# A change to a kernel

A Trainium2 kernel in Tile for eight cores. Each change is traced through the code before it is run; then its result is given, and at the end why.

## The inputs

From the reference program:

~~~python
D_MODEL = 1024
BATCH = 1
SEQ = 1024
DEPTH = 1
N_META = 16
CHUNK = 64
GDN_HEADS = 8
GDN_DK = 128
GDN_DV = 128
GDN_CONV = 4
RET_HEADS = 4
RET_DK = 256
RET_DV = 256
D_FF = 2816
FFN_CONV = 3
ROPE_BASE = 10000.0
EPS = 1e-6
GDN_QK = GDN_HEADS * GDN_DK
GDN_V = GDN_HEADS * GDN_DV
RET_QK = RET_HEADS * RET_DK
RET_V = RET_HEADS * RET_DV
IN_WIDTHS = (GDN_QK, GDN_QK, GDN_V, GDN_V, GDN_HEADS, GDN_HEADS,
             RET_QK, RET_QK, RET_V, RET_V, D_MODEL, D_MODEL)
D_IN = sum(IN_WIDTHS)
SPLIT_IDX = tuple(int(i) for i in np.cumsum(IN_WIDTHS)[:-1])
kernel_name = 'hybrid_gdn_retention_convffn_meta'
_drawn_inputs = setup_float32
def setup_float32(seed: int = 0) -> dict:
    key = jax.random.key(0)
    ks = jax.random.split(key, 16)
    f32 = jnp.float32
    nrm = lambda k, shape, s: jax.random.normal(k, shape, f32) * s
    dt = jnp.exp(jax.random.uniform(ks[6], (DEPTH, GDN_HEADS), f32, math.log(1e-3), math.log(1e-1)))
    return {
        'x': nrm(ks[0], (BATCH, SEQ, D_MODEL), 1.0),
        'meta': nrm(ks[1], (N_META, D_MODEL), 1.0),
        'norm1': 1.0 + nrm(ks[2], (DEPTH, D_MODEL), 0.02),
        'w_in': nrm(ks[3], (DEPTH, D_MODEL, D_IN), D_MODEL ** -0.5),
        'gdn_conv_w': nrm(ks[4], (DEPTH, GDN_CONV, 2 * GDN_QK + GDN_V), GDN_CONV ** -0.5),
        'gdn_a_log': jnp.log(jax.random.uniform(ks[5], (DEPTH, GDN_HEADS), f32, 1.0, 16.0)),
        'gdn_dt_bias': dt + jnp.log(-jnp.expm1(-dt)),
        'gdn_norm': 1.0 + nrm(ks[7], (DEPTH, GDN_DV), 0.02),
        'w_out': nrm(ks[8], (DEPTH, D_MODEL, D_MODEL), D_MODEL ** -0.5),
        'norm2': 1.0 + nrm(ks[9], (DEPTH, D_MODEL), 0.02),
        'w_ffn_up': nrm(ks[10], (DEPTH, D_MODEL, 2 * D_FF), D_MODEL ** -0.5),
        'ffn_conv_w': nrm(ks[11], (DEPTH, FFN_CONV, 2 * D_FF), FFN_CONV ** -0.5),
        'ffn_conv_b': nrm(ks[12], (DEPTH, 2 * D_FF), 0.02),
        'w_ffn_down': nrm(ks[13], (DEPTH, D_FF, D_MODEL), D_FF ** -0.5),
        'norm_f': 1.0 + nrm(ks[14], (D_MODEL,), 0.02),
    }
def setup_float32(seed=0):
    import zlib
    import numpy as np
    out = dict(_drawn_inputs(seed))
    spreads = {}
    factors = {'norm1': 3.116, 'gdn_norm': 8.0, 'norm2': 10.973, 'ffn_conv_b': 22.117, 'norm_f': 23.601}
    for name, (base, spread) in spreads.items():
        noise = np.random.default_rng([zlib.crc32(name.encode()), seed]).standard_normal(out[name].shape)
        drawn = base * np.exp(spread * noise) if base else spread * noise
        out[name] = __import__('jax').numpy.asarray(drawn.astype(out[name].dtype))
    for name, factor in factors.items():
        out[name] = (out[name] * factor).astype(out[name].dtype)
    return out
def setup_inputs():
    return {k: jnp.asarray(v).astype(jnp.bfloat16) for k, v in setup_float32(0).items()}
~~~

## The kernel

This version passes the check below. Parts that the changes do not touch are left out, as marked.

~~~python
import ml_dtypes
import numpy as np
import concourse.bass as bass
from concourse import mybir
from concourse.kernels.custom_comms.mesh import (
    tile_mesh_allgather_device,
    tile_mesh_alltoall_device,
)
BF = mybir.dt.bfloat16
F32 = mybir.dt.float32
AF = mybir.ActivationFunctionType
AL = mybir.AluOpType
AX = mybir.AxisListType
NPBF = ml_dtypes.bfloat16
NM = 16
L = 1040
HALF = 528
D = 1024
KT = 8
FF = 2816
NFF = 22
EPS = 1e-6
GROUPS = [list(range(8))]
def input_shard_spec():
    return {}
def chunk(n):
    return (0, NM) if n == 0 else (NM + 128 * (n - 1), 128)
def make_tables():
# ... lines 29 to 34 left out
    cb = np.stack([np.asarray(m, np.float32) for m in consts], 1).astype(NPBF)
# ... lines 36 to 39 left out
    pc = np.zeros((8, 128, 32), np.float64)
    mini = np.zeros((8, NM, NM), np.float32)
# ... lines 42 to 56 left out
        mini[core] = (ss <= cc) if hf == 0 else -1.0 * (ss > cc)
    return cb, rope, pc.astype(np.float32), mini.astype(NPBF)
def kernel(tc, ins, outs):
    nc = tc.nc
    V, S, G, T = nc.vector, nc.scalar, nc.gpsimd, nc.tensor
    out = outs[0][0]
    cb_np, rope_np, pc_np, mini_np = make_tables()
    cb_d = nc.inline_tensor(cb_np, name="cb_tab")
    rope_d = nc.inline_tensor(rope_np, name="rope_tab")
    pc_d = nc.inline_tensor(pc_np, name="pc_tab")
    mini_d = nc.inline_tensor(mini_np, name="mini_tab")
    pid = nc.partition_id()
    hf = pid % 2
    rh = pid // 2
    q4 = pid // 4
    x2 = ins["x"][0]
    wi = ins["w_in"][0].rearrange("(k p) c -> p k c", p=128)
    from contextlib import ExitStack
    es = ExitStack()
    with es:
        ps = es.enter_context(tc.tile_pool(name="ps", bufs=2, space=bass.MemoryType.PSUM))
        cst = es.enter_context(tc.tile_pool(name="cst", bufs=1))
        big = es.enter_context(tc.tile_pool(name="big", bufs=1))
        mh = cst.tile([128, 1], F32, name="mh")
        V.memset(mh[:], -0.5)
        def rsqrt_eps(o, i_):
            G.tensor_scalar(o, i_, EPS, 1.0, AL.add, AL.mult)
            G.tensor_tensor(o, o, mh[0:o.shape[0], :], AL.pow)
        NB = {"pp": 2, "pc": 4, "pr": 2}
        def pf(shape, nm, tag="pc"):
            return ps.tile(shape, F32, name=nm, tag=tag, bufs=NB[tag])
        def pb(shape, nm, tag="pc"):
            return ps.tile(shape, BF, name=nm, tag=tag, bufs=NB[tag])
        cb = cst.tile([128, 14, 128], BF, name="cb")
        nc.scalar.dma_start(out=cb[:, 0:4, :], in_=cb_d[:, 0:4, :])
        ident, tri, strl, ones = (cb[:, i, :] for i in range(4))
        mask2 = cb[:, 4:6, :]
        m1 = cb[:, 6:8, :]
        lmask = cb[:, 8:14, :]
        pc = cst.tile([128, 32], F32, name="pc")
        nc.scalar.dma_start(out=pc[:], in_=pc_d[bass.ds(pid, 1), :, :].rearrange("a p c -> p (a c)"))
        mini = cst.tile([NM, NM], BF, name="mini")
        nc.scalar.dma_start(out=mini[:], in_=mini_d[bass.ds(pid, 1), :, :].rearrange("a p c -> p (a c)"))
        eps = cst.tile([128, 1], F32, name="eps")
        V.memset(eps[:], EPS)
        stA = cst.tile([28, 128], BF, name="stA")
        nc.scalar.dma_start(out=stA[0:8, :], in_=ins["norm1"][0].rearrange("(k p) -> k p", p=128))
        nc.scalar.dma_start(out=stA[8:16, :], in_=ins["norm2"][0].rearrange("(k p) -> k p", p=128))
        for j in range(3):
            nc.scalar.dma_start(out=stA[16 + 4 * j:20 + 4 * j, :], in_=ins["gdn_conv_w"][0][:, bass.ds(pid * 128 + 1024 * j, 128)])
        psA = pb([128, 28], "psA", "pr")
        T.transpose(psA[:], stA[:], ident[0:28, 0:28])
        colA = cst.tile([128, 28], F32, name="colA")
        V.tensor_copy(colA[:], psA[:])
        n1, n2, cw = colA[:, 0:8], colA[:, 8:16], colA[:, 16:28]
        hd8 = cst.tile([128, 2, 8], BF, name="hd8")
        nc.scalar.dma_start(out=hd8[:, 0, :], in_=ins["gdn_a_log"][0].partition_broadcast(128))
        nc.scalar.dma_start(out=hd8[:, 1, :], in_=ins["gdn_dt_bias"][0].partition_broadcast(128))
        gnb = cst.tile([128, 128], BF, name="gnb")
        nc.scalar.dma_start(out=gnb[:], in_=ins["gdn_norm"][0].partition_broadcast(128))
        nfb = cst.tile([128, 1024], BF, name="nfb")
        stB = cst.tile([88, 2, 128], BF, name="stB")
        fcol = cst.tile([128, 4, 44], F32, name="fcol")
        hnT = big.tile([128, KT, L], BF, name="hnT", tag="H")
        xT = big.tile([128, KT, 130], BF, name="xT")
        recv = big.tile([128, 8, 390], BF, name="recv")
        NPRE = 2
        NPAIR = NFF // 2
        wup = ins["w_ffn_up"][0].rearrange("(k p) c -> p k c", p=128)
        wdn = ins["w_ffn_down"][0].rearrange("(k p) c -> p k c", p=128)
        ffw = {}
        def load_ff(pool, i):
            wu = pool.tile([128, KT, 2, 256], BF, name=f"wu{i}")
            wd = pool.tile([128, 2, D], BF, name=f"wd{i}")
            for h_ in range(2):
                c0 = h_ * FF + i * 256
                nc.sync.dma_start(out=wu[:, :, h_, :], in_=wup[:, :, c0:c0 + 256])
            nc.sync.dma_start(out=wd[:], in_=wdn[:, 2 * i:2 * i + 2, :])
            for e in range(2):
                ffw[2 * i + e] = (wu[:, :, :, e * 128:(e + 1) * 128], wd[:, e, :])
        pre = es.enter_context(tc.tile_pool(name="pre", bufs=1))
        mx = ExitStack()
        with mx:
            m = mx.enter_context(tc.tile_pool(name="mx", bufs=1))
            wk = mx.enter_context(tc.tile_pool(name="wk", bufs=2))
            wk1 = mx.enter_context(tc.tile_pool(name="wk1", bufs=1))
            w2p = mx.enter_context(tc.tile_pool(name="w2p", bufs=4))
            sx = ExitStack()
            xp = sx.enter_context(tc.tile_pool(name="xp", bufs=9))
            xq = sx.enter_context(tc.tile_pool(name="xq", bufs=2))
            wqk = w2p.tile([128, KT, 256], BF, name="wqk", tag="wr")
            wvt = w2p.tile([128, KT, 128], BF, name="wvt", tag="wr")
            wgt = w2p.tile([128, KT, 272], BF, name="wgt", tag="wr")
            wqkv = [wqk[:, :, 0:128], wqk[:, :, 128:256], wvt[:]]
            def load_x(i):
                t = xp.tile([128, D], BF, name="xt", tag="xt")
                if i == 0:
                    nc.sync.dma_start(out=t[0:NM, :], in_=ins["meta"][:, :])
                else:
                    nc.sync.dma_start(out=t[:], in_=x2[128 * (i - 1):128 * i, :])
                return t
            def norm_tile(i, t):
                c0, cn = chunk(i)
                sq = xp.tile([128, D], BF, name="sq", tag="sq", bufs=1)
                ms = xq.tile([128, 1], F32, name="ms", tag="ms")
                S.activation(sq[0:cn, :], t[0:cn, :], AF.Square, scale=1.0 / 32.0, accum_out=ms[0:cn, :])
                rs = xq.tile([128, 1], F32, name="rs", tag="rs")
                rsqrt_eps(rs[0:cn, :], ms[0:cn, :])
                xs = xq.tile([128, D], BF, name="xs", tag="xs")
                V.tensor_scalar(xs[0:cn, :], t[0:cn, :], rs[0:cn, :], None, AL.mult)
                pt = pb([128, KT, 128], "pt", "pr")
                for k in range(KT):
                    T.transpose(pt[:, k, 0:cn], xs[0:cn, k * 128:(k + 1) * 128], ident[0:cn, 0:cn])
                V.tensor_tensor(hnT[:, :, c0:c0 + cn], pt[:, :, 0:cn], n1.unsqueeze(2).to_broadcast([128, KT, cn]), AL.mult)
            offs = [0, 1024, 2048, 3072, 8208]
            xts = [load_x(i) for i in range(4)]
            for j, o in enumerate(offs[3:5]):
                nc.sync.dma_start(out=wgt[:, :, j * 128:(j + 1) * 128], in_=wi[:, :, bass.ds(pid * 128 + o, 128)])
            nc.sync.dma_start(out=wgt[:, :, 256:272], in_=wi[:, :, 4096:4112])
            xts += [load_x(i) for i in range(4, 9)]
            for j, o in enumerate(offs[0:3]):
                nc.sync.dma_start(out=wqkv[j], in_=wi[:, :, bass.ds(pid * 128 + o, 128)])
            nc.sync.dma_start(out=cb[:, 4:14, :], in_=cb_d[:, 4:14, :])
            gz = m.tile([128, 9, 256], BF, name="gz", tag="T5")
            V.memset(gz[:, 0, :], 0.0)
            gab = m.tile([128, 9, 2, 8], F32, name="gab")
            V.memset(gab[:, 0, :, :], 0.0)
            for n in range(9):
                norm_tile(n, xts[n])
                c0, cn = chunk(n)
                pg = pf([128, 512], "pg", "pp")
                for k in range(KT):
                    T.matmul(pg[0:cn, 0:272], lhsT=hnT[:, k, c0:c0 + cn], rhs=wgt[:, k, :], start=(k == 0), stop=(k == KT - 1))
# ... lines 190 to 194 left out
            zz = m.tile([128, 9, 2], F32, name="zz")
            V.tensor_reduce(zz[:], gab[:], AX.X, AL.add)
            hsel = m.tile([128, 2, 8], F32, name="hsel")
            V.tensor_tensor(hsel[:], hd8[:], oh.unsqueeze(1).to_broadcast([128, 2, 8]), AL.mult)
            hs = m.tile([128, 2], F32, name="hs")
            V.tensor_reduce(hs[:], hsel[:], AX.X, AL.add)
            z = m.tile([128, 2, 9], F32, name="z")
            V.tensor_scalar(z[:, 0, :], zz[:, :, 0], hs[:, 1:2], None, AL.add)
            V.tensor_scalar(z[:, 1, :], zz[:, :, 1], -1.0, None, AL.mult)
            az = m.tile([128, 2, 9], F32, name="az")
            V.tensor_scalar(az[:], z[:], -1.0, None, AL.mult)
            V.tensor_tensor(az[:], az[:], z[:], AL.max)
            ea = m.tile([128, 1], F32, name="ea")
            S.activation(ea[:], hs[:, 0:1], AF.Exp)
            S.activation(az[:], az[:], AF.Exp, scale=-1.0)
            S.activation(az[:], az[:], AF.Ln, bias=1.0)
            sp = m.tile([128, 2, 9], F32, name="sp")
            V.scalar_tensor_tensor(sp[:], z[:], 0.0, az[:], AL.max, AL.add)
            lgt = m.tile([128, 9], F32, name="lgt")
            V.tensor_scalar(lgt[:], sp[:, 0, :], ea[:], -1.0, AL.mult, AL.mult)
            V.memset(lgt[0:128, 0:1], 0.0)
            V.tensor_scalar(lgt[0:NM, 0:1], sp[0:NM, 0, 0:1], ea[0:NM, :], -1.0, AL.mult, AL.mult)
            lh = m.tile([128, 2, 9], BF, name="lh")
            V.tensor_copy(lh[:, 0, :], lgt[:])
            V.tensor_tensor(lh[:, 1, :], lgt[:], lh[:, 0, :], AL.subtract)
            lhf = m.tile([128, 2, 9], F32, name="lhf")
            V.tensor_copy(lhf[:], lh[:])
            pcol = pf([128, 3, 9], "pcol", "pr")
            for i, lt in enumerate((tri, strl, ones)):
                for e in range(2):
                    T.matmul(pcol[:, i, :], lhsT=lt, rhs=lh[:, e, :], start=(i == 0 and e == 0), stop=(e == 1), skip_group_check=True)
            ecol = m.tile([128, 3, 9], F32, name="ecol")
            S.activation(ecol[:], pcol[:], AF.Exp)
            neg = m.tile([128, 9], F32, name="neg")
            V.tensor_scalar(neg[:], ecol[:, 0, :], -1.0, None, AL.mult)
            LT = m.tile([128, 2, 9, 128], BF, name="LT", tag="T4")
# ... lines 231 to 233 left out
            ga = m.tile([128, 9, 128], BF, name="ga")
# ... lines 235 to 237 left out
            PA = m.tile([128, 9, 3, 128], BF, name="PA")
            Rr = m.tile([128, 9, 2, 128], BF, name="Rr")
            UL = m.tile([128, 9, 128], BF, name="UL")
            YX = m.tile([128, 9, 2, 128], BF, name="YX")
            Zt = m.tile([128, 9, 2, 128], BF, name="Zt")
            AQa = m.tile([128, 9, 2, 128], BF, name="AQa")
            St = m.tile([128, 9, 128], BF, name="St")
            GRPS = ([0], [1, 2, 3, 4], [5, 6, 7, 8])
            E2s = []
            er = m.tile([128, 9, 128], BF, name="er")
            for grp in GRPS:
                n0, ng = grp[0], len(grp)
                cn = chunk(n0)[1]
                C = slice(0, cn)
# ... lines 252 to 256 left out
                E = wk.tile([128, 4, 128], BF, name="E", tag="E")
                S.activation(E[C, 0:ng, C], pd[C, 0:ng, C], AF.Exp)
                pe = pf([128, 4, 128], "pe")
                for e in range(2):
                    T.matmul(pe[:, 0:ng, C], lhsT=ones, rhs=LT[:, e, gs, C], start=(e == 0), stop=(e == 1))
                S.activation(er[:, gs, C], pe[:, 0:ng, C], AF.Exp)
                for n in grp:
                    V.tensor_scalar(AQa[:, n, 1, :], ident, ecol[:, 2, n:n + 1], None, AL.mult)
                E2 = wk1.tile([128, 4, 2, 128], BF, name="E2", tag="E2", bufs=3)
                V.tensor_tensor(E2[C, 0:ng, :, C], E[C, 0:ng, C].unsqueeze(2).to_broadcast([cn, ng, 2, cn]), mask2[C, :, C].unsqueeze(1).to_broadcast([cn, ng, 2, cn]), AL.mult)
                E2s.append(E2)
            diag = m.tile([128, 12, 128], BF, name="diag")
            for j in range(12):
                G.tensor_scalar(diag[:, j, :], ident, cw[:, j:j + 1], 0.0, AL.mult, AL.add)
            u = m.tile([128, 3, 3 + L], BF, name="u", tag="T1")
            V.memset(u[:, :, 0:3], 0.0)
            qkv = m.tile([128, 3, L], BF, name="qkv")
            GR = [(0, 400), (400, 384), (784, 256)]
            for gi, (g0, gn) in enumerate(GR):
                for j in range(3):
                    pq = pf([128, 512], "pq", "pp")
                    for k in range(KT):
                        T.matmul(pq[:, 0:gn], lhsT=wqkv[j][:, k, :], rhs=hnT[:, k, g0:g0 + gn], start=(k == 0), stop=(k == KT - 1))
# ... lines 280 to 285 left out
            sqk = wk1.tile([128, 2, L], BF, name="sqk", tag="raw")
# ... lines 287 to 293 left out
            lqk = m.tile([128, 2, 9], F32, name="lqk")
            S.activation(lqk[:], pss[:], AF.Ln, bias=eps[:])
            fq = m.tile([128, 9], F32, name="fq")
            S.activation(fq[:], lqk[:, 0, :], AF.Exp, scale=-0.5)
            V.tensor_scalar(fq[:], fq[:], 128.0 ** -0.5, None, AL.mult)
            fq2 = m.tile([128, 9], F32, name="fq2")
            V.scalar_tensor_tensor(fq2[:], fq[:], 1.0 / 128.0, fq[:], AL.mult, AL.mult)
            nk = m.tile([128, 9], F32, name="nk")
            S.activation(nk[:], lqk[:, 1, :], AF.Exp, scale=0.5)
            sc = m.tile([128, 9], F32, name="sc")
            V.tensor_tensor(sc[:], lqk[:, 1, :], sp[:, 1, :], AL.add)
            S.activation(sc[:], sc[:], AF.Exp, scale=-1.0)
            kds = m.tile([128, 9], F32, name="kds")
            V.tensor_tensor(kds[:], sc[:], ecol[:, 1, :], AL.mult)
            xr = xp.tile([128, D], BF, name="xr", tag="xt")
            nc.sync.dma_start(out=xr[:], in_=x2[bass.ds(pid * 128, 128), :])
            xh0 = xp.tile([2, D], BF, name="xh0", tag="xt")
            xh1 = xp.tile([2, D], BF, name="xh1", tag="xt")
            nc.scalar.dma_start(out=xh0[:], in_=ins["meta"][14:16, :])
            nc.scalar.dma_start(out=xh1[:], in_=x2.rearrange("(j t) d -> j t d", t=128)[bass.ds((pid + 7) % 8, 1), 126:128, :].rearrange("a t d -> (a t) d"))
            xhs = xp.tile([2, D], BF, name="xhs", tag="xt")
# ... lines 315 to 324 left out
            rr = mx.enter_context(tc.tile_pool(name="rr", bufs=1, reuse_waits="tile"))
# ... lines 326 to 330 left out
            AQ = m.tile([128, 9, 2, 128], BF, name="AQ", tag="T4")
            for grp, E2 in zip(GRPS, E2s):
                n0, ng = grp[0], len(grp)
                cn = chunk(n0)[1]
                C = slice(0, cn)
# ... lines 336 to 352 left out
                ptu = pb([128, 4, 128], "ptu")
                for i, n in enumerate(grp):
                    T.transpose(ptu[C, i, C], PA[C, n, 0, C], ident[C, C])
                S.copy(UL[C, gs, C], ptu[C, 0:ng, C])
                for n in grp:
                    V.tensor_tensor(YX[C, n, 0, C], PA[C, n, 0, C], m1[C, 0, C], AL.mult)
                    V.tensor_tensor(YX[C, n, 1, C], UL[C, n, C], m1[C, 1, C], AL.mult)
                V.tensor_tensor(YX[C, gs, :, C], ident[C, C].unsqueeze(1).unsqueeze(1).to_broadcast([cn, ng, 2, cn]), YX[C, gs, :, C], AL.subtract)
            for lv in range(6):
                Lm = m.tile([128, 9, 128], BF, name="Lm", tag="Lm", bufs=3)
                for grp in GRPS:
                    n0, ng = grp[0], len(grp)
                    cn = chunk(n0)[1]
                    C = slice(0, cn)
                    gs = slice(n0, n0 + ng)
                    nl = 3 if cn == NM else 6
                    if lv >= nl:
                        continue
# ... lines 371 to 374 left out
                    W = wk.tile([128, 4, 128], BF, name="W", tag="W")
# ... lines 376 to 379 left out
                    def cols(t, par):
                        return t.rearrange("p (g two b) -> p g two b", two=2, b=b)[:, :, par, :]
# ... lines 382 to 389 left out
            for grp in GRPS:
                n0, ng = grp[0], len(grp)
                cn = chunk(n0)[1]
                C = slice(0, cn)
# ... lines 394 to 403 left out
            for n in range(8):
                cn = chunk(n)[1]
                C = slice(0, cn)
                pst = pf([128, 128], "pst")
                T.matmul(pst[:], lhsT=PA[C, n, 2, :], rhs=Zt[C, n, 0, :], start=True, stop=(n == 0))
                if n > 0:
                    T.matmul(pst[:], lhsT=AQ[:, n, 1, :], rhs=St[:, n, :], start=False, stop=True)
                V.tensor_copy(St[:, n + 1, :], pst[:])
            send = m.tile([128, 8, 3, 130], BF, name="send")
            for n in range(9):
                c0, cn = chunk(n)
                C = slice(0, cn)
                po = pf([128, 128], "po")
                T.matmul(po[C, :], lhsT=PA[C, n, 1, C], rhs=Zt[C, n, 0, :], start=True, stop=(n == 0))
                if n > 0:
                    T.matmul(po[C, :], lhsT=AQ[:, n, 0, :], rhs=St[:, n, :], start=False, stop=True)
                jk = wk.tile([128, 128], BF, name="jk", tag="jk")
                so = wk.tile([128, 4], F32, name="so", tag="so")
                S.activation(jk[C, :], po[C, :], AF.Square, accum_out=so[C, 0:1])
                V.tensor_scalar(so[C, 1:2], so[C, 0:1], fq2[C, n:n + 1], None, AL.mult)
                rsqrt_eps(so[C, 2:3], so[C, 1:2])
                V.tensor_tensor(so[C, 3:4], so[C, 2:3], fq[C, n:n + 1], AL.mult)
                ya = wk.tile([128, 128], BF, name="ya", tag="ya")
                V.scalar_tensor_tensor(ya[C, :], po[C, :], so[C, 3:4], ga[C, n, :], AL.mult, AL.mult)
                pty = pb([128, 128], "pty")
                T.transpose(pty[:, C], ya[C, :], ident[C, C])
                if n > 0:
                    S.copy(send[:, n - 1, 0, 2:130], pty[:, 0:128])
                if n < 8:
                    V.tensor_copy(send[:, n, 0, 0:2], pty[:, cn - 2:cn])
            hh = rr.tile([128, KT, HALF], BF, name="hh")
            nc.sync.dma_start(out=hh[:], in_=hnT[:, :, bass.ds(hf * 512, HALF)])
            rope = rr.tile([128, 2, HALF], BF, name="rope")
            nc.scalar.dma_start(out=rope[:], in_=rope_d[:, :, bass.ds(hf * 512, HALF)])
            def load_r(o):
                w = w2p.tile([128, KT, 256], BF, name="wr", tag="wr")
                nc.sync.dma_start(out=w[:], in_=wi[:, :, bass.ds(rh * 256 + o, 256)])
                return w
            rqk = rr.tile([128, 2, 2, HALF], BF, name="rqk")
            for j, o in enumerate((4112, 5136)):
                w = load_r(o)
                raw = wk1.tile([128, 2, HALF], BF, name="raw", tag="raw")
# ... lines 446 to 451 left out
                t1 = wk1.tile([128, 2, HALF], BF, name="t1", tag="t1")
                t2 = wk1.tile([128, 2, HALF], BF, name="t2", tag="t2")
# ... lines 454 to 458 left out
            vp = rr.tile([128, 5, 256], BF, name="vp")
            vf = rr.tile([NM, 256], BF, name="vf")
# ... lines 461 to 467 left out
            kr = rr.tile([128, 5, 256], BF, name="kr")
# ... lines 469 to 474 left out
            scT = rr.tile([128, 5, 128], BF, name="scT")
            for n in range(5):
                c0, cn = chunk(n)
                C = slice(0, cn)
# ... lines 479 to 482 left out
            Sr = rr.tile([128, 5, 512], BF, name="Sr")
            psr = pf([128, 512], "psr", "pr")
            for n in range(5):
                cn = chunk(n)[1]
                C = slice(0, cn)
# ... lines 488 to 491 left out
            sall = m.tile([128, 8, 512], BF, name="sall", tag="T1")
            tile_mesh_allgather_device(tc, sall[:], Sr[:, 4, :], "R p f -> S p R f", replica_groups=GROUPS)
            spr = rr.tile([128, 512], BF, name="spr")
# ... lines 495 to 497 left out
            gr = rr.tile([128, 5, 512], BF, name="gr")
            for n in range(5):
                c0, cn = chunk(n)
                for j, w in enumerate((wgr, wgb)):
                    pr = pf([128, 256], "prg", "pp")
                    for k in range(KT):
                        T.matmul(pr[0:cn, :], lhsT=hh[:, k, c0:c0 + cn], rhs=w[:, k, :], start=(k == 0), stop=(k == KT - 1))
                    S.activation(gr[0:cn, n, j * 256:(j + 1) * 256], pr[0:cn, :], AF.Silu if j == 0 else AF.Tanh, scale=1.0 if j == 0 else 0.5)
                C = slice(0, cn)
                G.tensor_scalar(gr[C, n, 256:512], gr[C, n, 256:512], 0.5, 0.5, AL.mult, AL.add)
                G.tensor_tensor(gr[C, n, 0:256], gr[C, n, 0:256], gr[C, n, 256:512], AL.mult)
            for n in range(5):
                c0, cn = chunk(n)
                C = slice(0, cn)
                po = pf([128, 256], "por", "pr")
                T.matmul(po[C, :], lhsT=scT[C, n, C], rhs=vp[C, n, :], start=True, stop=False)
                for b in range(2):
                    if n > 0:
                        T.matmul(po[C, :], lhsT=rqk[:, 0, b, c0:c0 + cn], rhs=Sr[:, n - 1, b * 256:(b + 1) * 256], start=False, stop=False)
                for b in range(2):
                    T.matmul(po[C, :], lhsT=rqk[:, 0, b, c0:c0 + cn], rhs=spr[:, b * 256:(b + 1) * 256], start=False, stop=(b == 1))
                jk = wk.tile([128, 256], BF, name="jkr", tag="jkr")
                so = wk.tile([128, 4], F32, name="sor", tag="so")
                osb = wk.tile([128, 256], F32, name="osb", tag="osb")
                S.mul(osb[C, :], po[C, :], pc[C, 5 + n:6 + n])
                S.activation(jk[C, :], osb[C, :], AF.Square, scale=1.0 / 16.0, accum_out=so[C, 0:1])
                rsqrt_eps(so[C, 2:3], so[C, 0:1])
                yb = wk.tile([128, 256], BF, name="yb", tag="yb")
                V.scalar_tensor_tensor(yb[C, :], osb[C, :], so[C, 2:3], gr[C, n, 0:256], AL.mult, AL.mult)
                pty = pb([128, 2, 128], "ptyb", "pr")
                for b in range(2):
                    T.transpose(pty[:, b, C], yb[C, b * 128:(b + 1) * 128], ident[C, C])
                for hh_ in range(2):
                    if n > 0:
                        S.copy(send[:, 4 * hh_ + n - 1, 1:3, 2:130], pty[:, :, 0:128])
                    if n < 4:
                        V.tensor_copy(send[:, 4 * hh_ + n, 1:3, 0:2], pty[:, :, cn - 2:cn])
            wo = big.tile([128, KT, D], BF, name="wo", tag="H")
            for k in range(KT):
                nc.sync.dma_start(out=wo[:, k, :], in_=ins["w_out"][0].rearrange("(k p) c -> p k c", p=128)[:, k, :])
            for i in range(NPRE):
                load_ff(pre, i)
            for tp in range(3):
                nc.scalar.dma_start(out=stB[44 * (tp % 2):44 * (tp % 2) + 44, tp // 2, :], in_=ins["ffn_conv_w"][0][tp].rearrange("(k p) -> k p", p=128))
            nc.scalar.dma_start(out=stB[44:88, 1, :], in_=ins["ffn_conv_b"][0].rearrange("(k p) -> k p", p=128))
            nc.scalar.dma_start(out=nfb[:], in_=ins["norm_f"][:].partition_broadcast(128))
            pfc = pb([128, 2, 88], "pfc", "pr")
            for i in range(2):
                T.transpose(pfc[:, i, :], stB[:, i, :], ident[0:88, 0:88])
            V.tensor_copy(fcol[:].rearrange("p a b -> p (a b)"), pfc[:].rearrange("p a b -> p (a b)"))
            tile_mesh_alltoall_device(tc, recv[:], send[:].rearrange("p a b c -> p a (b c)"), "R p S f -> S p R f", replica_groups=GROUPS)
        fx = es.enter_context(tc.tile_pool(name="fx", bufs=1, reuse_waits="tile"))
        fw = es.enter_context(tc.tile_pool(name="fw", bufs=3, reuse_waits="tile"))
        for i in range(NPRE, NPAIR):
            load_ff(fx, i)
        yT = fx.tile([128, KT, 130], BF, name="yT")
        rv_ = recv[:].rearrange("p (r h) (e c) -> p r h e c", h=2, e=3)
        V.tensor_tensor(yT[:].rearrange("p (r e) c -> p r e c", e=2), rv_[:, :, :, 0, :], recv[:].rearrange("p (r h) f -> p r h f", h=2)[:, :, bass.ds(q4, 1), 130:390].rearrange("p r a (e c) -> p r (a e) c", e=2), AL.add)
        h2 = fx.tile([128, KT, 130], BF, name="h2")
        h2n = fx.tile([128, KT, 130], BF, name="h2n")
        sq2 = fx.tile([128, KT, 130], BF, name="sq2")
        hn2 = fx.tile([128, KT, 130], BF, name="hn2")
        for b0, bn in ((0, 3), (3, 3), (6, 2)):
            pw = pf([128, 3, 130], "pwo", "pp")
            for b in range(b0, b0 + bn):
                for k in range(KT):
# ... lines 564 to 570 left out
        rst = fx.tile([128, 130], F32, name="rst")
        S.activation(rst[:], pss2[:], AF.Sqrt, bias=eps[:], scale=1.0 / D)
        rsb = fx.tile([128, 130], F32, name="rsb")
# ... lines 574 to 581 left out
        for i in range(NFF):
            uv = []
            for h_ in range(2):
# ... lines 585 to 588 left out
                t = fw.tile([128, 128], F32, name="ft", tag=f"ft{h_}")
                S.activation(t[:], pu[:, 2:130], AF.Identity, bias=fcol[:, 3, blk:blk + 1], scale=fcol[:, 2, blk:blk + 1])
                V.scalar_tensor_tensor(t[:], pu[:, 1:129], fcol[:, 1, blk:blk + 1], t[:], AL.mult, AL.add)
                o_ = fw.tile([128, 128], BF, name="fo", tag=f"fo{h_}")
                V.scalar_tensor_tensor(o_[:], pu[:, 0:128], fcol[:, 0, blk:blk + 1], t[:], AL.mult, AL.add)
                uv.append(o_)
            sa = fw.tile([128, 128], BF, name="sa", tag="sa")
            S.activation(sa[:], uv[0][:], AF.Silu)
            gg = fw.tile([128, 128], BF, name="gg", tag="gg")
# ... lines 598 to 600 left out
        fin = fx.tile([128, D], BF, name="fin")
        s3 = fx.tile([128, 4], F32, name="s3")
        jf = fx.tile([128, D], BF, name="jf")
# ... lines 604 to 609 left out
        allo = fx.tile([128, 8, D], BF, name="allo")
# ... lines 611 to 613 left out
~~~

## The check

Each version is built for the chip and then run in the instruction-level simulator with its race detector on. The run must end, and the outputs must be finite and agree with the reference within bounds. A version can fail by a data race, a semaphore race, a deadlock, NaN or inf, wrong values, a read of memory that it has not written, or a refusal by the build. The simulator fills memory that was never written with NaN and refuses most reads of bytes that still belong to an earlier tile. Tile gives a tile its slot at its first write; tiles of one tag take their slots in the order in which the code first writes them, while other ready work may be reordered; a deadlock over slots is found when the kernel is built.

## Change 1, to the kernel above

~~~diff
--- before.py
+++ after.py
@@ -77,49 +77,38 @@
         ps = es.enter_context(tc.tile_pool(name="ps", bufs=2, space=bass.MemoryType.PSUM))
         cst = es.enter_context(tc.tile_pool(name="cst", bufs=1))
         big = es.enter_context(tc.tile_pool(name="big", bufs=1))
-        mh = cst.tile([128, 1], F32, name="mh")
+        mh = cst.tile([128, 4], F32, name="mh")
         V.memset(mh[:], -0.5)
         def rsqrt_eps(o, i_):
             G.tensor_scalar(o, i_, EPS, 1.0, AL.add, AL.mult)
-            G.tensor_tensor(o, o, mh[0:o.shape[0], :], AL.pow)
+            G.tensor_tensor(o, o, mh[0:o.shape[0], 0:o.shape[1]], AL.pow)
         NB = {"pp": 2, "pc": 4, "pr": 2}
         def pf(shape, nm, tag="pc"):
             return ps.tile(shape, F32, name=nm, tag=tag, bufs=NB[tag])
         def pb(shape, nm, tag="pc"):
             return ps.tile(shape, BF, name=nm, tag=tag, bufs=NB[tag])
         cb = cst.tile([128, 14, 128], BF, name="cb")
-        nc.scalar.dma_start(out=cb[:, 0:4, :], in_=cb_d[:, 0:4, :])
         ident, tri, strl, ones = (cb[:, i, :] for i in range(4))
         mask2 = cb[:, 4:6, :]
         m1 = cb[:, 6:8, :]
         lmask = cb[:, 8:14, :]
         pc = cst.tile([128, 32], F32, name="pc")
-        nc.scalar.dma_start(out=pc[:], in_=pc_d[bass.ds(pid, 1), :, :].rearrange("a p c -> p (a c)"))
         mini = cst.tile([NM, NM], BF, name="mini")
-        nc.scalar.dma_start(out=mini[:], in_=mini_d[bass.ds(pid, 1), :, :].rearrange("a p c -> p (a c)"))
         eps = cst.tile([128, 1], F32, name="eps")
         V.memset(eps[:], EPS)
-        stA = cst.tile([28, 128], BF, name="stA")
-        nc.scalar.dma_start(out=stA[0:8, :], in_=ins["norm1"][0].rearrange("(k p) -> k p", p=128))
-        nc.scalar.dma_start(out=stA[8:16, :], in_=ins["norm2"][0].rearrange("(k p) -> k p", p=128))
-        for j in range(3):
-            nc.scalar.dma_start(out=stA[16 + 4 * j:20 + 4 * j, :], in_=ins["gdn_conv_w"][0][:, bass.ds(pid * 128 + 1024 * j, 128)])
-        psA = pb([128, 28], "psA", "pr")
-        T.transpose(psA[:], stA[:], ident[0:28, 0:28])
+        stA = cst.tile([16, 128], BF, name="stA")
+        stC = cst.tile([12, 128], BF, name="stC")
+        hd8 = cst.tile([128, 2, 8], BF, name="hd8")
+        gnb = cst.tile([128, 128], BF, name="gnb")
+        nfb = cst.tile([128, 1024], BF, name="nfb")
         colA = cst.tile([128, 28], F32, name="colA")
-        V.tensor_copy(colA[:], psA[:])
         n1, n2, cw = colA[:, 0:8], colA[:, 8:16], colA[:, 16:28]
-        hd8 = cst.tile([128, 2, 8], BF, name="hd8")
-        nc.scalar.dma_start(out=hd8[:, 0, :], in_=ins["gdn_a_log"][0].partition_broadcast(128))
-        nc.scalar.dma_start(out=hd8[:, 1, :], in_=ins["gdn_dt_bias"][0].partition_broadcast(128))
-        gnb = cst.tile([128, 128], BF, name="gnb")
-        nc.scalar.dma_start(out=gnb[:], in_=ins["gdn_norm"][0].partition_broadcast(128))
-        nfb = cst.tile([128, 1024], BF, name="nfb")
         stB = cst.tile([88, 2, 128], BF, name="stB")
         fcol = cst.tile([128, 4, 44], F32, name="fcol")
         hnT = big.tile([128, KT, L], BF, name="hnT", tag="H")
         xT = big.tile([128, KT, 130], BF, name="xT")
-        recv = big.tile([128, 8, 390], BF, name="recv")
+        recvA = big.tile([128, 8, 130], BF, name="recvA")
+        recvB = big.tile([128, 8, 260], BF, name="recvB")
         NPRE = 2
         NPAIR = NFF // 2
         wup = ins["w_ffn_up"][0].rearrange("(k p) c -> p k c", p=128)
@@ -140,7 +129,7 @@
             m = mx.enter_context(tc.tile_pool(name="mx", bufs=1))
             wk = mx.enter_context(tc.tile_pool(name="wk", bufs=2))
             wk1 = mx.enter_context(tc.tile_pool(name="wk1", bufs=1))
-            w2p = mx.enter_context(tc.tile_pool(name="w2p", bufs=4))
+            w2p = mx.enter_context(tc.tile_pool(name="w2p", bufs=5))
             sx = ExitStack()
             xp = sx.enter_context(tc.tile_pool(name="xp", bufs=9))
             xq = sx.enter_context(tc.tile_pool(name="xq", bufs=2))
@@ -169,14 +158,31 @@
                     T.transpose(pt[:, k, 0:cn], xs[0:cn, k * 128:(k + 1) * 128], ident[0:cn, 0:cn])
                 V.tensor_tensor(hnT[:, :, c0:c0 + cn], pt[:, :, 0:cn], n1.unsqueeze(2).to_broadcast([128, KT, cn]), AL.mult)
             offs = [0, 1024, 2048, 3072, 8208]
-            xts = [load_x(i) for i in range(4)]
+            LD = nc.sync.dma_start
+            LD(out=cb[:, 0:1, :], in_=cb_d[:, 0:1, :])
+            xts = [load_x(0), load_x(1)]
+            LD(out=stA[0:8, :], in_=ins["norm1"][0].rearrange("(k p) -> k p", p=128))
+            LD(out=stA[8:16, :], in_=ins["norm2"][0].rearrange("(k p) -> k p", p=128))
+            xts += [load_x(2), load_x(3)]
             for j, o in enumerate(offs[3:5]):
-                nc.sync.dma_start(out=wgt[:, :, j * 128:(j + 1) * 128], in_=wi[:, :, bass.ds(pid * 128 + o, 128)])
-            nc.sync.dma_start(out=wgt[:, :, 256:272], in_=wi[:, :, 4096:4112])
+                LD(out=wgt[:, :, j * 128:(j + 1) * 128], in_=wi[:, :, bass.ds(pid * 128 + o, 128)])
+            LD(out=wgt[:, :, 256:272], in_=wi[:, :, 4096:4112])
             xts += [load_x(i) for i in range(4, 9)]
-            for j, o in enumerate(offs[0:3]):
-                nc.sync.dma_start(out=wqkv[j], in_=wi[:, :, bass.ds(pid * 128 + o, 128)])
-            nc.sync.dma_start(out=cb[:, 4:14, :], in_=cb_d[:, 4:14, :])
+            LD(out=pc[:], in_=pc_d[bass.ds(pid, 1), :, :].rearrange("a p c -> p (a c)"))
+            LD(out=hd8[:, 0, :], in_=ins["gdn_a_log"][0].partition_broadcast(128))
+            LD(out=hd8[:, 1, :], in_=ins["gdn_dt_bias"][0].partition_broadcast(128))
+            for j in range(3):
+                LD(out=stC[4 * j:4 * j + 4, :], in_=ins["gdn_conv_w"][0][:, bass.ds(pid * 128 + 1024 * j, 128)])
+            LD(out=wqkv[0], in_=wi[:, :, bass.ds(pid * 128 + offs[0], 128)])
+            LD(out=wqkv[1], in_=wi[:, :, bass.ds(pid * 128 + offs[1], 128)])
+            LD(out=cb[:, 1:6, :], in_=cb_d[:, 1:6, :])
+            LD(out=wqkv[2], in_=wi[:, :, bass.ds(pid * 128 + offs[2], 128)])
+            LD(out=gnb[:], in_=ins["gdn_norm"][0].partition_broadcast(128))
+            LD(out=mini[:], in_=mini_d[bass.ds(pid, 1), :, :].rearrange("a p c -> p (a c)"))
+            LD(out=cb[:, 6:14, :], in_=cb_d[:, 6:14, :])
+            psA = pb([128, 16], "psA", "pr")
+            T.transpose(psA[:], stA[:], ident[0:16, 0:16])
+            V.tensor_copy(colA[:, 0:16], psA[:])
             gz = m.tile([128, 9, 256], BF, name="gz", tag="T5")
             V.memset(gz[:, 0, :], 0.0)
             gab = m.tile([128, 9, 2, 8], F32, name="gab")
@@ -201,19 +207,21 @@
             z = m.tile([128, 2, 9], F32, name="z")
             V.tensor_scalar(z[:, 0, :], zz[:, :, 0], hs[:, 1:2], None, AL.add)
             V.tensor_scalar(z[:, 1, :], zz[:, :, 1], -1.0, None, AL.mult)
-            az = m.tile([128, 2, 9], F32, name="az")
-            V.tensor_scalar(az[:], z[:], -1.0, None, AL.mult)
-            V.tensor_tensor(az[:], az[:], z[:], AL.max)
-            ea = m.tile([128, 1], F32, name="ea")
-            S.activation(ea[:], hs[:, 0:1], AF.Exp)
-            S.activation(az[:], az[:], AF.Exp, scale=-1.0)
-            S.activation(az[:], az[:], AF.Ln, bias=1.0)
+            az = m.tile([128, 19], F32, name="az")
+            zf = z[:].rearrange("p a b -> p (a b)")
+            V.tensor_scalar(az[:, 0:18], zf, -1.0, None, AL.mult)
+            V.tensor_tensor(az[:, 0:18], az[:, 0:18], zf, AL.min)
+            V.tensor_copy(az[:, 18:19], hs[:, 0:1])
+            S.activation(az[:], az[:], AF.Exp)
+            ea = az[:, 18:19]
+            az2 = m.tile([128, 2, 9], F32, name="az2")
+            S.activation(az2[:], az[:, 0:18].rearrange("p (a b) -> p a b", a=2), AF.Ln, bias=1.0)
             sp = m.tile([128, 2, 9], F32, name="sp")
-            V.scalar_tensor_tensor(sp[:], z[:], 0.0, az[:], AL.max, AL.add)
+            V.scalar_tensor_tensor(sp[:], z[:], 0.0, az2[:], AL.max, AL.add)
             lgt = m.tile([128, 9], F32, name="lgt")
-            V.tensor_scalar(lgt[:], sp[:, 0, :], ea[:], -1.0, AL.mult, AL.mult)
+            V.tensor_scalar(lgt[:], sp[:, 0, :], ea, -1.0, AL.mult, AL.mult)
             V.memset(lgt[0:128, 0:1], 0.0)
-            V.tensor_scalar(lgt[0:NM, 0:1], sp[0:NM, 0, 0:1], ea[0:NM, :], -1.0, AL.mult, AL.mult)
+            V.tensor_scalar(lgt[0:NM, 0:1], sp[0:NM, 0, 0:1], az[0:NM, 18:19], -1.0, AL.mult, AL.mult)
             lh = m.tile([128, 2, 9], BF, name="lh")
             V.tensor_copy(lh[:, 0, :], lgt[:])
             V.tensor_tensor(lh[:, 1, :], lgt[:], lh[:, 0, :], AL.subtract)
@@ -266,8 +274,11 @@
                 V.tensor_tensor(E2[C, 0:ng, :, C], E[C, 0:ng, C].unsqueeze(2).to_broadcast([cn, ng, 2, cn]), mask2[C, :, C].unsqueeze(1).to_broadcast([cn, ng, 2, cn]), AL.mult)
                 E2s.append(E2)
             diag = m.tile([128, 12, 128], BF, name="diag")
+            psC = pb([128, 12], "psC", "pr")
+            T.transpose(psC[:], stC[:], ident[0:12, 0:12])
+            V.tensor_copy(cw, psC[:])
             for j in range(12):
-                G.tensor_scalar(diag[:, j, :], ident, cw[:, j:j + 1], 0.0, AL.mult, AL.add)
+                V.tensor_scalar(diag[:, j, :], ident, cw[:, j:j + 1], None, AL.mult)
             u = m.tile([128, 3, 3 + L], BF, name="u", tag="T1")
             V.memset(u[:, :, 0:3], 0.0)
             qkv = m.tile([128, 3, L], BF, name="qkv")
@@ -409,28 +420,33 @@
                 if n > 0:
                     T.matmul(pst[:], lhsT=AQ[:, n, 1, :], rhs=St[:, n, :], start=False, stop=True)
                 V.tensor_copy(St[:, n + 1, :], pst[:])
-            send = m.tile([128, 8, 3, 130], BF, name="send")
-            for n in range(9):
-                c0, cn = chunk(n)
-                C = slice(0, cn)
-                po = pf([128, 128], "po")
-                T.matmul(po[C, :], lhsT=PA[C, n, 1, C], rhs=Zt[C, n, 0, :], start=True, stop=(n == 0))
-                if n > 0:
-                    T.matmul(po[C, :], lhsT=AQ[:, n, 0, :], rhs=St[:, n, :], start=False, stop=True)
-                jk = wk.tile([128, 128], BF, name="jk", tag="jk")
-                so = wk.tile([128, 4], F32, name="so", tag="so")
-                S.activation(jk[C, :], po[C, :], AF.Square, accum_out=so[C, 0:1])
-                V.tensor_scalar(so[C, 1:2], so[C, 0:1], fq2[C, n:n + 1], None, AL.mult)
-                rsqrt_eps(so[C, 2:3], so[C, 1:2])
-                V.tensor_tensor(so[C, 3:4], so[C, 2:3], fq[C, n:n + 1], AL.mult)
-                ya = wk.tile([128, 128], BF, name="ya", tag="ya")
-                V.scalar_tensor_tensor(ya[C, :], po[C, :], so[C, 3:4], ga[C, n, :], AL.mult, AL.mult)
-                pty = pb([128, 128], "pty")
-                T.transpose(pty[:, C], ya[C, :], ident[C, C])
-                if n > 0:
-                    S.copy(send[:, n - 1, 0, 2:130], pty[:, 0:128])
-                if n < 8:
-                    V.tensor_copy(send[:, n, 0, 0:2], pty[:, cn - 2:cn])
+            sendA = m.tile([128, 8, 130], BF, name="sendA")
+            sendB = m.tile([128, 8, 2, 130], BF, name="sendB")
+            for grp in GRPS:
+                n0, ng = grp[0], len(grp)
+                cn = chunk(n0)[1]
+                C = slice(0, cn)
+                gs = slice(n0, n0 + ng)
+                po = pf([128, 4, 128], "po")
+                so = wk.tile([128, 3, 4], F32, name="so", tag="so")
+                for i, n in enumerate(grp):
+                    T.matmul(po[C, i, :], lhsT=PA[C, n, 1, C], rhs=Zt[C, n, 0, :], start=(i == 0), stop=(n == 0), skip_group_check=True)
+                    if n > 0:
+                        T.matmul(po[C, i, :], lhsT=AQ[:, n, 0, :], rhs=St[:, n, :], start=False, stop=True, skip_group_check=True)
+                    jk = wk.tile([128, 128], BF, name="jk", tag="jk")
+                    S.activation(jk[C, :], po[C, i, :], AF.Square, accum_out=so[C, 0, i:i + 1])
+                V.tensor_tensor(so[C, 1, 0:ng], so[C, 0, 0:ng], fq2[C, gs], AL.mult)
+                rsqrt_eps(so[C, 2, 0:ng], so[C, 1, 0:ng])
+                V.tensor_tensor(so[C, 2, 0:ng], so[C, 2, 0:ng], fq[C, gs], AL.mult)
+                ya = wk.tile([128, 4, 128], BF, name="ya", tag="ya")
+                pty = pb([128, 4, 128], "pty")
+                for i, n in enumerate(grp):
+                    V.scalar_tensor_tensor(ya[C, i, :], po[C, i, :], so[C, 2, i:i + 1], ga[C, n, :], AL.mult, AL.mult)
+                    T.transpose(pty[:, i, C], ya[C, i, :], ident[C, C])
+                if n0 > 0:
+                    S.copy(sendA[:, n0 - 1:n0 - 1 + ng, 2:130], pty[:, 0:ng, :])
+                nh = min(ng, 8 - n0)
+                V.tensor_copy(sendA[:, n0:n0 + nh, 0:2], pty[:, 0:nh, cn - 2:cn])
             hh = rr.tile([128, KT, HALF], BF, name="hh")
             nc.sync.dma_start(out=hh[:], in_=hnT[:, :, bass.ds(hf * 512, HALF)])
             rope = rr.tile([128, 2, HALF], BF, name="rope")
@@ -506,32 +522,40 @@
                 C = slice(0, cn)
                 G.tensor_scalar(gr[C, n, 256:512], gr[C, n, 256:512], 0.5, 0.5, AL.mult, AL.add)
                 G.tensor_tensor(gr[C, n, 0:256], gr[C, n, 0:256], gr[C, n, 256:512], AL.mult)
-            for n in range(5):
-                c0, cn = chunk(n)
-                C = slice(0, cn)
-                po = pf([128, 256], "por", "pr")
-                T.matmul(po[C, :], lhsT=scT[C, n, C], rhs=vp[C, n, :], start=True, stop=False)
-                for b in range(2):
-                    if n > 0:
-                        T.matmul(po[C, :], lhsT=rqk[:, 0, b, c0:c0 + cn], rhs=Sr[:, n - 1, b * 256:(b + 1) * 256], start=False, stop=False)
-                for b in range(2):
-                    T.matmul(po[C, :], lhsT=rqk[:, 0, b, c0:c0 + cn], rhs=spr[:, b * 256:(b + 1) * 256], start=False, stop=(b == 1))
-                jk = wk.tile([128, 256], BF, name="jkr", tag="jkr")
-                so = wk.tile([128, 4], F32, name="sor", tag="so")
-                osb = wk.tile([128, 256], F32, name="osb", tag="osb")
-                S.mul(osb[C, :], po[C, :], pc[C, 5 + n:6 + n])
-                S.activation(jk[C, :], osb[C, :], AF.Square, scale=1.0 / 16.0, accum_out=so[C, 0:1])
-                rsqrt_eps(so[C, 2:3], so[C, 0:1])
-                yb = wk.tile([128, 256], BF, name="yb", tag="yb")
-                V.scalar_tensor_tensor(yb[C, :], osb[C, :], so[C, 2:3], gr[C, n, 0:256], AL.mult, AL.mult)
-                pty = pb([128, 2, 128], "ptyb", "pr")
-                for b in range(2):
-                    T.transpose(pty[:, b, C], yb[C, b * 128:(b + 1) * 128], ident[C, C])
+            for grp in ([0], [1, 2, 3, 4]):
+                n0, ng = grp[0], len(grp)
+                cn = chunk(n0)[1]
+                C = slice(0, cn)
+                gs = slice(n0, n0 + ng)
+                so = wk.tile([128, 3, 4], F32, name="sor", tag="so")
+                pos = []
+                for i, n in enumerate(grp):
+                    c0 = chunk(n)[0]
+                    if i % 2 == 0:
+                        pos.append(pf([128, 2, 256], "por", "pr"))
+                    po = pos[-1][C, i % 2, :]
+                    T.matmul(po, lhsT=scT[C, n, C], rhs=vp[C, n, :], start=(i % 2 == 0), stop=False, skip_group_check=True)
+                    for b in range(2):
+                        if n > 0:
+                            T.matmul(po, lhsT=rqk[:, 0, b, c0:c0 + cn], rhs=Sr[:, n - 1, b * 256:(b + 1) * 256], start=False, stop=False, skip_group_check=True)
+                    for b in range(2):
+                        T.matmul(po, lhsT=rqk[:, 0, b, c0:c0 + cn], rhs=spr[:, b * 256:(b + 1) * 256], start=False, stop=(b == 1), skip_group_check=True)
+                    jk = wk.tile([128, 256], BF, name="jkr", tag="jkr")
+                    S.activation(jk[C, :], po, AF.Square, accum_out=so[C, 0, i:i + 1])
+                V.tensor_tensor(so[C, 1, 0:ng], so[C, 0, 0:ng], pc[C, 10 + n0:10 + n0 + ng], AL.mult)
+                rsqrt_eps(so[C, 2, 0:ng], so[C, 1, 0:ng])
+                V.tensor_tensor(so[C, 2, 0:ng], so[C, 2, 0:ng], pc[C, 5 + n0:5 + n0 + ng], AL.mult)
+                yb = wk1.tile([128, 4, 256], BF, name="yb", tag="yb")
+                pty = pb([128, 4, 2, 128], "ptyb", "pp")
+                for i, n in enumerate(grp):
+                    V.scalar_tensor_tensor(yb[C, i, :], pos[i // 2][C, i % 2, :], so[C, 2, i:i + 1], gr[C, n, 0:256], AL.mult, AL.mult)
+                    for b in range(2):
+                        T.transpose(pty[:, i, b, C], yb[C, i, b * 128:(b + 1) * 128], ident[C, C])
                 for hh_ in range(2):
-                    if n > 0:
-                        S.copy(send[:, 4 * hh_ + n - 1, 1:3, 2:130], pty[:, :, 0:128])
-                    if n < 4:
-                        V.tensor_copy(send[:, 4 * hh_ + n, 1:3, 0:2], pty[:, :, cn - 2:cn])
+                    if n0 > 0:
+                        (S.copy if hh_ else V.tensor_copy)(sendB[:, 4 * hh_ + n0 - 1:4 * hh_ + n0 - 1 + ng, :, 2:130], pty[:, 0:ng, :, :])
+                    nh = min(ng, 4 - n0)
+                    V.tensor_copy(sendB[:, 4 * hh_ + n0:4 * hh_ + n0 + nh, :, 0:2], pty[:, 0:nh, :, cn - 2:cn])
             wo = big.tile([128, KT, D], BF, name="wo", tag="H")
             for k in range(KT):
                 nc.sync.dma_start(out=wo[:, k, :], in_=ins["w_out"][0].rearrange("(k p) c -> p k c", p=128)[:, k, :])
@@ -545,14 +569,14 @@
             for i in range(2):
                 T.transpose(pfc[:, i, :], stB[:, i, :], ident[0:88, 0:88])
             V.tensor_copy(fcol[:].rearrange("p a b -> p (a b)"), pfc[:].rearrange("p a b -> p (a b)"))
-            tile_mesh_alltoall_device(tc, recv[:], send[:].rearrange("p a b c -> p a (b c)"), "R p S f -> S p R f", replica_groups=GROUPS)
+            tile_mesh_alltoall_device(tc, recvA[:], sendA[:], "R p S f -> S p R f", replica_groups=GROUPS)
+            tile_mesh_alltoall_device(tc, recvB[:], sendB[:].rearrange("p a b c -> p a (b c)"), "R p S f -> S p R f", replica_groups=GROUPS)
         fx = es.enter_context(tc.tile_pool(name="fx", bufs=1, reuse_waits="tile"))
         fw = es.enter_context(tc.tile_pool(name="fw", bufs=3, reuse_waits="tile"))
         for i in range(NPRE, NPAIR):
             load_ff(fx, i)
         yT = fx.tile([128, KT, 130], BF, name="yT")
-        rv_ = recv[:].rearrange("p (r h) (e c) -> p r h e c", h=2, e=3)
-        V.tensor_tensor(yT[:].rearrange("p (r e) c -> p r e c", e=2), rv_[:, :, :, 0, :], recv[:].rearrange("p (r h) f -> p r h f", h=2)[:, :, bass.ds(q4, 1), 130:390].rearrange("p r a (e c) -> p r (a e) c", e=2), AL.add)
+        V.tensor_tensor(yT[:].rearrange("p (r e) c -> p r e c", e=2), recvA[:].rearrange("p (r e) c -> p r e c", e=2), recvB[:].rearrange("p (r h) f -> p r h f", h=2)[:, :, bass.ds(q4, 1), :].rearrange("p r a (e c) -> p r (a e) c", e=2), AL.add)
         h2 = fx.tile([128, KT, 130], BF, name="h2")
         h2n = fx.tile([128, KT, 130], BF, name="h2n")
         sq2 = fx.tile([128, KT, 130], BF, name="sq2")
~~~

### Trace

1. Hunks, in the diff's order.
 - `mh` becomes [128,4]; `rsqrt_eps` slices it to the operand's width.
 - The constant loads leave the scalar queue. `stA` is now 16 rows, `stC` is new with 12 rows, and `recv` is split into `recvA` and `recvB`.
 - `w2p` has five buffers.
 - Loads are issued on sync in a new order, and `psA` holds only the norms.
 - `az` is [128,19], with one Exp for 18 gates and `hs`; `az2` is new.
 - `psC` (tag "pr") fills `cw`, and `diag` moves to Vector.
 - The GDN output is grouped: `po`, `pty` in "pc"; `sendA`, `sendB`.
 - The retention output is grouped: `por` in "pr", `ptyb` in "pp", and new use of `pc` columns 10 to 14.
 - There are two alltoalls, and `yT` reads both receivers.

2. `mh[0:o.shape[0], 0:o.shape[1]]`: for `rs[0:cn,:]` the slice is [cn,1]. For `so[C, 2, 0:ng]`, ng is 1 or 4, so it is [16,1] or [128,4]. All four columns are set by `V.memset(mh[:], -0.5)`. The operands are SBUF fp32, so GpSimd touches no PSUM. Closed.

3. Does each constant have a writer before its reader? `cb[:, 0:1]` gives `ident`. `cb[:, 1:6]` gives `tri`, `strl`, `ones` and `mask2`. `cb[:, 6:14]` gives `m1` and `lmask`. `stA` rows 0..7 and 8..15 are written before `T.transpose(psA[:], stA[:], ident[0:16, 0:16])`, and `n1` is copied before `norm_tile(0)`. `pc`, `hd8`, `gnb` and `mini` are loaded before the gate code. `nfb` keeps its later load.

4. `stC` gets rows 0..3, 4..7 and 8..11. `psC` is [128,12] from [12,128], and `V.tensor_copy(cw, psC[:])` fills `colA[:, 16:28]` before `diag` reads it. The transposes have even counts (16 and 12) from an aligned start, so the Trainium skill's PSUM rule about two-byte transposes writing in pairs is met. The one-operand multiply for `diag` equals the old multiply plus zero. Closed.

5. Gate arithmetic: min(-z, z) is -|z|, so Exp of it equals the old Exp of max(-z, z) with scale -1. Column 18 is copied from `hs[:, 0:1]` before the Exp, so all 19 columns are written. `az2` is Ln(1+e). `ea` and `az[0:NM, 18:19]` are [P,1]. Closed.

6. GDN bank: `po` is 4*128*4 = 2048 bytes, one bank. For group [1,2,3,4], i=0 has `start=True` and clears the bits over all four quadrants. Its second matmul adds. At i=1, `start=False` meets clear bits in columns 128..255 and overwrites, then adds; i=3 does the same in columns 384..511. In group [0], C is 16 and only one matmul runs. Does ACT read i=0 while TensorE writes i=1 in one bank? Tile's bank tracker serializes two engines on one bank within a tensor. Closed.

7. Scaling: `so[C,0]` holds sums, row 1 is the sum times `fq2`, row 2 is the root times `fq`. These are the old formulas, and only columns 0..ng-1 are read.

8. `sendA`: n0=0 writes destination 0, columns 0:2, from `pty[:, 0:1, 14:16]`. n0=1 writes destinations 0..3 columns 2:130 and destinations 1..4 columns 0:2 (nh=4). n0=5 writes 4..7 and, with nh=3, 5..7. Every byte is written once. `pty` is 1024 bytes.

9. Retention: `por` is 2*256*4 = 2048 bytes. Group [1,2,3,4] takes two "pr" slots and holds both until `yb`; "pr" has two. Does anything inside need a third? `ptyb` is in "pp", and group [0]'s `por` is released after its `yb`. `pfc` comes later. No cycle. `ptyb` is 4*2*128*2 = 2048 bytes. For n=1, `start=True` at half 0; half 1 starts on clear bits. n=3 and n=4 repeat this in the second bank.

10. Values: the old mean was of (po*pc5/16)². The new one is sum(po²)*`pc[C, 10+n0:...]`, so columns 10..14 must hold pc5²/256. The lines of `make_tables` that fill `pc` are left out; the table is 32 wide, so the read is in bounds, but its contents cannot be confirmed here. The final factor `pc[5+n]` restores the removed `S.mul`.

11. `sendB`: n0=0 writes destinations 0 and 4, columns 0:2. n0=1 writes 0..3 and 4..7 columns 2:130, then nh=3 writes 1..3 and 5..7 columns 0:2. Complete. The copy's two engines read one `ptyb` bank; the tracker orders them.

12. Receivers: the old `rv_[:, :, :, 0, :]` took source 2r+h as block (r,h). `recvA` rearranged "(r e)" gives the same. `recvB` drops the first 130 columns and keeps `bass.ds(q4, 1)`. Shapes are [128,4,2,130] throughout. Each alltoall has its own buffers; the helper's semaphores are not printed, so nothing is claimed about its inside.

13. Space at the `rr` stage, padded to 32 bytes, over printed tiles: `cst` 8000, `big` 24960, `m` 76416, `wk` 7808, `wk1` 16576, `w2p` 5*4352 = 21760, `rr` 32960. Without `pre` this is 188480. `pre` is 24576 if each named weight tile has its own slot, giving 213056 against about 208 KiB; counted as 212992, that is 64 bytes over. If the tag comes from the variable names `wu` and `wd`, it is 12288, giving 200768, which fits. The Trainium skill gives the limit only as about 208 KiB. The earlier total is 207808 under the first reading, so growth is 5248. This stays open, and left-out tiles could add to it.

14. Slots in `w2p`: five for the tiles of one tag, first written in code order; a larger count only loosens the waits. `yb` in `wk1` has one buffer, and group [1..4] waits for group [0]'s transposes, which need nothing later. Closed.

15. Weighing: no ordering, initialization or shape fault was followed to a failure. The open risks are space in step 13 (first met, at the build) and the unseen `pc` columns. The riskiest new access is the shared-bank `por` accumulation, closed by `start=(i % 2 == 0)`. The forecast is a narrow pass, with a refusal for space the main alternative.

Verdict before the run: it passes the check (chance of passing: 57 in 100).

### Result

The version was refused by the build.

~~~text
ValueError: Not enough space for pool "rr" with 32.1875 kb per partition, max_allocated=0 in MemoryType.SB. There was 31.96875 kb per partition left
Pool allocated at kernel.py:384
~~~

## Trying a fix

Step 13 found it. Its 32960 bytes for "rr" are the message's 32.1875 kb; 31.96875 kb is 32736, so 224 are missing. The change's 256-byte `stC` outlives its only reader, `psC`. In `xq`, which likely closes before "rr", it frees enough and keeps five weight buffers.

~~~diff
--- before.py
+++ after.py
@@ -98,5 +98,4 @@
         V.memset(eps[:], EPS)
         stA = cst.tile([16, 128], BF, name="stA")
-        stC = cst.tile([12, 128], BF, name="stC")
         hd8 = cst.tile([128, 2, 8], BF, name="hd8")
         gnb = cst.tile([128, 128], BF, name="gnb")
@@ -134,4 +133,5 @@
             xp = sx.enter_context(tc.tile_pool(name="xp", bufs=9))
             xq = sx.enter_context(tc.tile_pool(name="xq", bufs=2))
+            stC = xq.tile([12, 128], BF, name="stC", tag="stC", bufs=1)
             wqk = w2p.tile([128, KT, 256], BF, name="wqk", tag="wr")
             wvt = w2p.tile([128, KT, 128], BF, name="wvt", tag="wr")
~~~

The room left becomes 32992 bytes against 32960, a margin of 32. The `xp` and `xq` stage holds 24960 bytes, well under that room, and `cst` returns to its old size for the `fx` stage. The thin margin relies on `xq` being closed before "rr". Behind the refusal remain the unseen `pc` columns 10 to 14 and the two alltoalls. A pass is the more likely outcome. Chance of passing: 76 in 100.

The patched version passed the check.

The patched version passed, so moving `stC` cures the shortage; it was not run on a chip. The cause guessed that `xq` closes before "rr" in lines left out; the pass supports that. Nothing of the change is given up: `stC` keeps its own slot until `xq` closes, and five `w2p` buffers remain. The margin of 32 bytes is computed, not printed. Lowering `bufs=5` would also free space, at the cost of a part of the change.

## Why change 1 failed

The rule comes from the message: a pool must fit in what the SBUF pools still open leave per partition. Before the change 32736 + 5248 = 37984 bytes were left where "rr" opens, 5024 more than it needs. That spare protected these lines, and the growth of 5248 exceeds it. The fifth `w2p` slot, 4352 bytes, is the largest part; `stC` at 256 is a small one, but more than the shortage.

On a chip. The build refuses this version, so no program exists and nothing reaches a chip.

The trace in hindsight. Step 13 left open what the code could settle, and step 15 weighed it too lightly. With `pre` at 24576 the total is 213056, "64 bytes over", yet step 15 forecast "a narrow pass".

The tag question was left undecided. `name=f"wu{i}"` and `name=f"wd{i}"` give each pair its own name, and `load_ff(pre, i)` runs NPRE = 2 times to preload two pairs in a `bufs=1` pool, pointless if both shared one slot. The message bears this out: at 12288 the pool would have fitted with over 12000 bytes to spare. If the limit is exactly 212992, the shortage of 224 means that 160 further bytes come from something not in the sum.

Step 14 closed `w2p` on waits, which holds; its fifth slot's bytes were already in step 13's sum. The second risk, `pc` columns 10 to 14 in step 10, stands unchanged in the patched version, which passed, so it was no fault.

To carry over. When a change raises `bufs` or adds tiles in a kernel near its SBUF limit, settle whether separately named tiles of a `bufs=1` pool each take a slot before closing the byte sum, and treat a printed-lines total already over the limit as a refusal.
